# A change to a kernel

A Trainium2 kernel in Tile. Each change is traced through the code before it is run; then its result is given, and at the end why.

## The inputs

From the reference program:

~~~python
D_MODEL = 1024
BATCH = 1
SEQ = 2048
DEPTH = 1
EPS = 1e-6
N_HEADS_ATT = 8
N_KV_HEADS = 2
HEAD_DIM_ATT = 64
GROUP_SIZE = N_HEADS_ATT // N_KV_HEADS
WINDOW = 128
BLOCK = 128
N_HEADS_M = 4
HEAD_DIM_M = 128
CHUNK = 128
CONV_WIDTH = 3
ATT_Q = N_HEADS_ATT * HEAD_DIM_ATT
ATT_KV = N_KV_HEADS * HEAD_DIM_ATT
M_W = N_HEADS_M * HEAD_DIM_M
MIX_WIDTH = ATT_Q + M_W
N_GATES = 4 * N_HEADS_M
IN_SIZES = [ATT_Q, ATT_KV, ATT_KV, M_W, M_W, M_W, M_W, N_GATES]
IN_COLS = int(sum(IN_SIZES))
IN_SPLITS = [int(s) for s in np.cumsum(IN_SIZES)[:-1]]
D_FF = ((8 * D_MODEL // 3 + 255) // 256) * 256
N_MOD = 6
kernel_name = "hymba_style_attn_mlstm_encoder_layer"
_drawn_inputs = setup_inputs
def setup_inputs(seed: int = 0) -> dict:
    key = jax.random.key(seed)
    ks = jax.random.split(key, 20)
    nrm = lambda k, shape, scale: jax.random.normal(k, shape, jnp.float32) * scale
    gain = lambda k, shape: 1.0 + 0.02 * jax.random.normal(k, shape, jnp.float32)
    fb = jnp.linspace(3.0, 6.0, N_HEADS_M, dtype=jnp.float32)
    b_gates = jnp.concatenate([
        nrm(ks[8], (DEPTH, N_HEADS_M), 0.1),
        fb + nrm(ks[9], (DEPTH, N_HEADS_M), 0.1),
        nrm(ks[10], (DEPTH, N_HEADS_M), 0.1),
        fb + nrm(ks[11], (DEPTH, N_HEADS_M), 0.1),
    ], axis=-1)
    return {
        "x": nrm(ks[0], (BATCH, SEQ, D_MODEL), 1.0),
        "c": nrm(ks[1], (BATCH, D_MODEL), 1.0),
        "w_mod": nrm(ks[2], (DEPTH, D_MODEL, N_MOD * D_MODEL), D_MODEL ** -0.5),
        "b_mod": nrm(ks[3], (DEPTH, N_MOD * D_MODEL), 0.02),
        "g_norm1": gain(ks[4], (DEPTH, D_MODEL)),
        "w_in": nrm(ks[5], (DEPTH, D_MODEL, IN_COLS), D_MODEL ** -0.5),
        "conv_w": nrm(ks[6], (DEPTH, CONV_WIDTH, 2 * M_W), CONV_WIDTH ** -0.5),
        "conv_b": nrm(ks[7], (DEPTH, 2 * M_W), 0.02),
        "b_gates": b_gates,
        "sink": nrm(ks[12], (DEPTH, N_HEADS_ATT), 0.5),
        "g_attn_out": gain(ks[13], (DEPTH, ATT_Q)),
        "g_mlstm_out": gain(ks[14], (DEPTH, M_W)),
        "w_out": nrm(ks[15], (DEPTH, MIX_WIDTH, D_MODEL), MIX_WIDTH ** -0.5),
        "g_norm2": gain(ks[16], (DEPTH, D_MODEL)),
        "w_ffn_in": nrm(ks[17], (DEPTH, D_MODEL, 2 * D_FF), D_MODEL ** -0.5),
        "w_ffn_out": nrm(ks[18], (DEPTH, D_FF, D_MODEL), D_FF ** -0.5),
        "g_final": gain(ks[19], (D_MODEL,)),
    }
def setup_inputs(seed=0):
    import zlib
    import numpy as np
    out = dict(_drawn_inputs(seed))
    spreads = {}
    factors = {'g_norm1': 6.535,
     'conv_b': 200.0,
     'sink': 8.0,
     'g_attn_out': 63.798,
     'g_mlstm_out': 100.645,
     'g_norm2': 13.715,
     'g_final': 22.283}
    for name, (base, spread) in spreads.items():
        noise = np.random.default_rng([zlib.crc32(name.encode()), seed]).standard_normal(out[name].shape)
        drawn = base * np.exp(spread * noise) if base else spread * noise
        out[name] = __import__('jax').numpy.asarray(drawn.astype(out[name].dtype))
    for name, factor in factors.items():
        out[name] = (out[name] * factor).astype(out[name].dtype)
    return out
~~~

## The kernel

This version passes the check below. Parts that the changes do not touch are left out, as marked.

~~~python
import math
from collections import deque
from contextlib import ExitStack
from itertools import chain, islice
import concourse.bass as bass
import concourse.tile as tile
from concourse import mybir
from concourse.masks import make_identity
from concourse._compat import with_exitstack
F32 = mybir.dt.float32
F32R = mybir.dt.float32r
BF16 = mybir.dt.bfloat16
# ... lines 13 to 15 left out
MUL, ADD, SUB, MAX, MIN = ALU.mult, ALU.add, ALU.subtract, ALU.max, ALU.min
PSUM = bass.MemoryType.PSUM
DRAM = bass.MemoryType.DRAM
P = 128
T = 2048
D = 1024
KT = D // P
NT = T // P
NB = T // 512
DFF = 2816
HA, KV, HD = 8, 2, 64
HM = 4
# ... lines 28 to 31 left out
def hybrid_layer_kernel(
    ctx: ExitStack, tc: tile.TileContext,
    x, c, w_mod, b_mod, g_norm1, w_in, conv_w, conv_b, b_gates, sink,
    g_attn_out, g_mlstm_out, w_out, g_norm2, w_ffn_in, w_ffn_out, g_final, out,
):
    nc = tc.nc
    pe, dve, act, pool, sp = nc.tensor, nc.vector, nc.scalar, nc.gpsimd, nc.sync
# ... lines 39 to 41 left out
    cp = ctx.enter_context(tc.tile_pool(name="const", bufs=1))
    dp = ctx.enter_context(tc.tile_pool(name="dram", bufs=1, space=DRAM))
    pp = ctx.enter_context(tc.tile_pool(name="psum", bufs=2, space=PSUM))
    def bank(tag, name):
        return pp.tile([P, 512], F32, tag=tag, name=name, bufs={"g": 2, "a": 2, "b": 1, "c": 2, "d": 1}[tag])
    def mm3(o, lh, ll, rh, rl, first, last, skip=False):
        pe.matmul(o, lh, rh, start=first, stop=False, skip_group_check=skip)
        pe.matmul(o, lh, rl, start=False, stop=False, skip_group_check=skip)
        pe.matmul(o, ll, rh, start=False, stop=last, skip_group_check=skip)
    vst_d = dp.tile([T, KV, 2, HD], F32, name="vst_d")
    vaug_d = dp.tile([T, HM, 129], F32, name="vaug_d")
    qk_d = dp.tile([2, HM, NB, P, 512], F32, name="qk_d")
    qst_d = dp.tile([HA, P, T], F32, name="qst_d")
    kst_d = dp.tile([KV, 2, P, T], F32, name="kst_d")
# ... lines 56 to 63 left out
    ident = cp.tile([P, P], F32, name="ident")
    make_identity(nc, ident)
    ones_r = cp.tile([P, P], F32R, name="ones_r")
    dve.memset(ones_r.bitcast(F32), 1.0)
    ones = ones_r.bitcast(F32)
    cols = cp.tile([P, 112], F32, name="cols")
    sc_col = cp.tile([P, KT], F32, name="sc_col")
    mod = cp.tile([P, 6, KT], F32, name="mod")
    gs1 = cp.tile([P, KT], F32, name="gs1")
    gs2 = cp.tile([P, KT], F32, name="gs2")
    cvw = cp.tile([P, 3, KT], F32, name="cvw")
    cvb = cp.tile([P, KT], F32, name="cvb")
    gml = cp.tile([P, HM], F32, name="gml")
    O_G1, O_BM, O_G2, O_CB, O_CW, O_GA, O_GM, N_A, N_B = 0, 8, 56, 64, 72, 96, 100, 56, 48
    def rsqrt(pl, v, n, d, tag, bufs=2):
        vv, hh, yi, a = (pl.tile([P, n], dt, tag=tag + i, name=tag + i, bufs=bufs)
# ... lines 80 to 87 left out
        for _ in range(3):
# ... lines 89 to 94 left out
    def put_soon(k, f, *args):
        soon.append([k, f, args])
    def beat(k=1):
# ... lines 98 to 101 left out
        for _, f, args in sorted(due, key=lambda e: e[0]):
            f(*args)
    def pull(n=1):
        while n > 0:
# ... lines 106 to 108 left out
            elif next(fill[0], None) is None:
# ... lines 110 to 114 left out
        while any(f is g for f in fill):
            pull()
    def split(src, hi, lo):
        act.activation(hi, src, AF.Copy)
        dve.tensor_tensor(lo, src, hi.bitcast(F32), SUB)
    xs, s2s = ExitStack(), ExitStack()
    hp = ctx.enter_context(tc.tile_pool(name="big", bufs=1, side="left"))
    def big(i, name, shape=(P, 2, 512), dt=F32R):
        return hp.tile(list(shape), dt, tag=f"big{i}", name=name)
    class Kt:
        def __init__(self, n, name):
            self.t = [[big(8 * n + 4 * z + i, name) for i in range(4)] for z in range(2)]
# ... lines 127 to 129 left out
    def squares(pl, xt):
        ssq = pl.tile([P, 4], F32, tag="ssq", name="ssq")
        for i in range(4):
            square(pl, xt, i, ssq)
        return ssq
    def square(pl, xt, i, ssq):
        jk = pl.tile([P, D], BF16, tag="junk", name="junk", bufs=1)
        act.activation(jk, xt[i], AF.Square, accum_out=ssq[:, i:i + 1])
    def scaled(xt, r, on_act=False):
        for i in range(4):
            if on_act:
                act.activation(xt[i], xt[i], AF.Copy, scale=r[:, i:i + 1])
            else:
                dve.tensor_scalar(xt[i], xt[i], r[:, i:i + 1], None, MUL)
    def turned(t, xt, k, tag, gs, shift):
        ps = bank(tag, "trn")
        for i in range(4):
            pe.transpose(ps[:, i * P:(i + 1) * P], xt[i][:, k * P:(k + 1) * P], ident)
        act.activation(t, ps, AF.Identity, bias=shift[:, k:k + 1], scale=gs[:, k:k + 1])
    def turned_split(pl, xt, k, gs, shift, dst):
        t = pl.tile([P, 512], F32, tag="ntmp", name="ntmp", bufs=2)
        turned(t, xt, k, "bd"[k % 2], gs, shift)
        dve.tensor_copy(dst(0, k), t)
        dve.tensor_tensor(dst(1, k), t, dst(0, k).bitcast(F32), SUB)
    wm_slots = deque(range(8, 16))
    def load_mod(m, z):
        r = []
        for k in range(0, KT, 2):
            w = big(wm_slots[0], "wmod", (P, 2, 512), F32)
            wm_slots.rotate(-1)
            sp.dma_start(w, w_mod[k * P:(k + 2) * P, m * D + z * 512:m * D + (z + 1) * 512]
# ... lines 161 to 195 stand in the diff
        wslots.rotate(-1)
        r = pl.tile([P, D], F32, tag="wraw", name="wraw", bufs=1)
        v = lambda t: t.rearrange("p (a b) -> p a b", a=KT)
        sp.dma_start(v(r), w_in[:, c0:c0 + P].rearrange("(k p) c -> p k c", p=P))
        yield None
        hi = pl.tile([P, D], F32R, tag=f"w{i}h", name="whi", bufs=1)
        lo = pl.tile([P, D], F32R, tag=f"w{i}l", name="wlo", bufs=1)
        act.activation(hi, r, AF.Copy)
        for u in range(4):
            q = slice(u * 256, (u + 1) * 256)
            pool.tensor_tensor(lo[:, q], r[:, q], hi[:, q].bitcast(F32), SUB)
            yield v(hi), v(lo)
    def proj_cols(c0):
        *_, w = cols_steps(c0)
        return w
    ready, coming = deque(), deque()
    def next_cols():
        w = ready.popleft()
        if coming and not ready:
            g = cols_steps(coming.popleft())
            put_soon(6, next, g)
            for u in range(3):
                put_soon(40 + 5 * u, next, g)
            put_soon(55, lambda: ready.append(next(g)))
        return w
    maskb = cp.tile([P, 2, P], F32, name="maskb")
    s1 = xs.enter_context(tc.tile_pool(name="sx", bufs=2, side="left", reuse_waits="tile"))
    with tc.tile_pool(name="sw", bufs=2, side="right", reuse_waits="tile") as sw:
        hand, pre = ExitStack(), ExitStack()
        others = {getattr(mybir.EngineType, e) for e in ("DVE", "Activation", "Pool", "SP")}
        hand.enter_context(tc.manual_schedule(engines={mybir.EngineType.PE}))
# ... lines 227 to 233 stand in the diff
            r = []
            for i in range(4):
                t = (big(20 + 4 * n + i, "xt", (P, D), F32) if n in (1, 2) else
                     s1.tile([P, D], F32, tag="x4", name="xt", bufs=4))
                sp.dma_start(t, x[(4 * n + i) * P:(4 * n + i + 1) * P, :])
                r.append(t)
            return r
        xts = [load_x(0)]
        wm = {(m, 0): load_mod(m, 0) for m in (1, 0)}
        ps = bank("a", "colps")
        pe.transpose(ps[:, :KT], c8, ident[:KT, :KT])
        cc8 = s1.tile([P, KT], F32, name="cc8", bufs=1)
        th = s1.tile([P, KT], F32, name="th", bufs=1)
        dve.tensor_copy(cc8, ps[:, :KT])
# ... lines 248 to 253 stand in the diff
            dve.tensor_copy(cols[:, o:o + n], ps[:, :n])
        columns_of(0, 0, N_A)
        dve.memset(maskb, 0.0)
        pool.affine_select(maskb[:, 0, :], maskb[:, 0, :], pattern=[[1, P]], compare_op=ALU.is_ge,
                           fill=NEG, base=0, channel_multiplier=-1)
# ... lines 259 to 265 stand in the diff
        BD = (slice(0, 4), slice(4, 8))
        def scales(z):
            dve.scalar_tensor_tensor(gs1[:, BD[z]], mod[:, 1, BD[z]], 1.0, cols[:, O_G1 + 4 * z:O_G1 + 4 * z + 4], ADD, MUL)
        def load_nat(z):
            w4 = w_in[z * 512:(z + 1) * 512].rearrange("(k p) c -> p k c", p=P)
            r = [big(16 + 4 * z, "wnr", (P, 4, 144), F32)] + [big(17 + 4 * z + i, "wnr", (P, 2, 512), F32) for i in range(2)]
            sp.dma_start(r[0][:, :, 0:128], w4[:, :, C_VA:C_VA + 128])
            sp.dma_start(r[0][:, :, 128:144], w4[:, :, C_G:C_G + 16])
            for i in range(2):
                sp.dma_start(r[1 + i], w4[:, 2 * i:2 * i + 2, C_VM:C_VM + 512])
            return r
# ... lines 277 to 286 stand in the diff
        def nat_lo(k):
            dve.tensor_tensor(wl[:, k, 144:], nat_part(k), wh[:, k, 144:].bitcast(F32), SUB)
        def norm1(n, xt):
            hT.append(Kt(n, f"hT{n}"))
            if n > 1:
                scaled(xt, rsqrt(s1, ssq2 if n == 2 else squares(s1, xt), 4, D, "rs"))
            yield True
            for k in range(KT):
                turned_split(s1, xt, k, gs1, mod[:, 0, :], hT[n])
                yield True
        wrow = deque(["big24", "big25", "big26", "big27"])
        def mod_row(m):
            for z in range(2):
                acc = sw.tile([P, 512], F32, tag="macc", name="macc", bufs=1)
                if m == 2:
                    br = s1.tile([1, 512], F32, tag="mrow", name="brow", bufs=1)
                    sp.dma_start(br, b_mod[:, m * D + z * 512:m * D + (z + 1) * 512])
                for k in range(0, KT, 2):
                    w = (hp if "b" in wrow[0] else sw if "m" in wrow[0] else wp).tile([P, 2, 512], F32, tag=wrow[0], name="wmod", bufs=1)
# ... lines 306 to 308 left out
                    for i in range(2):
                        if k + i == 0:
                            dve.tensor_scalar(acc, w[:, 0, :], sc_col[:, 0:1], None, MUL)
                        else:
                            dve.scalar_tensor_tensor(acc, w[:, i, :], sc_col[:, k + i:k + i + 1], acc, MUL, ADD)
                hi = sw.tile([P, 512], F32R, tag="macch", name="macch", bufs=1)
                lo = sw.tile([P, 512], F32R, tag="maccl", name="maccl", bufs=1)
                split(acc, hi, lo)
                yield True
                ps = bank("c", "modrow")
# ... lines 319 to 321 left out
                    dve.tensor_tensor(br, ps[:1, :], br, ADD)
                    sp.dma_start(gate_d[0:1, z * 512:(z + 1) * 512], br)
                    continue
                row = sw.tile([P, 512], F32, tag="macch", name="mrow", bufs=1)
                act.activation(row, ps, AF.Copy)
                for k in range(4):
                    rk = row[:, k * P:(k + 1) * P]
                    dve.tensor_tensor_reduce(out=rk, in0=rk, in1=ident, op0=MUL, op1=ADD, scale=1.0, scalar=0.0,
                                             accum_out=mod[:, m, 4 * z + k:4 * z + k + 1])
            if m != 2:
                o = O_BM + m * KT
                dve.tensor_tensor(mod[:, m, :], mod[:, m, :], cols[:, o:o + KT], ADD)
        def nat_mm(n, i, pa, pv, ks):
            for o, cs in ((pa[:, :NA], slice(0, NA)), (pv[:, :NV], slice(NA, NA + NV))):
                for k in ks:
                    lh, ll = (hT[n](s, k, slice(i * P, (i + 1) * P)) for s in (0, 1))
                    mm3(o, lh, ll, wh[:, k, cs], wl[:, k, cs], k == 0, k == KT - 1)
# ... lines 339 to 351 stand in the diff
            tps[k] = ps = bank("bd"[k % 2], "trn")
            for i in range(4):
                pe.transpose(ps[:, i * P:(i + 1) * P], x0[i][:, k * P:(k + 1) * P], ident)
        def turn(k):
            t = s1.tile([P, 512], F32, tag="ntmp", name="ntmp", bufs=2)
            act.activation(t, tps.pop(k), AF.Identity, bias=mod[:, 0, k:k + 1], scale=gs1[:, k:k + 1])
            act.activation(h0(0, k), t, AF.Copy)
            tps[k] = t
        def low(k):
            dve.tensor_tensor(h0(1, k), tps.pop(k), h0(0, k).bitcast(F32), SUB)
# ... lines 362 to 466 stand in the diff
                w_first = proj_cols(C_KM)
            for i in range(4):
                tt = 4 * n + i
                if tt < 3:
                    pa, pv = ops[i]
                else:
                    pa, pv = bank("g", "pa"), bank("a", "pv")
                ev = EVERY[n][i]
                if tt == 7:
                    columns_of(1, N_A, N_B)
# ... lines 477 to 483 stand in the diff
                    deque(nrm, 0)
                    wrow = deque(["w1h", "w1l", "wm0", "wm1"])
                    xs.close()
# ... lines 487 to 493 stand in the diff
                dve.tensor_tensor(vs[:, :, 1, :], pav, vs[:, :, 0, :].bitcast(F32), SUB)
                dve.tensor_tensor(gn[:, :, :, :, tt], pa[:, 128:144].rearrange("p (d y h) -> p y d h", d=2, y=2), bgv, ADD)
# ... lines 496 to 505 stand in the diff
    rT, wT, eT, dec = (s2.tile([P, P], F32, name=n, bufs=1) for n in ("rT", "wT", "eT", "dec"))
    def proj_mm(ps, w, n):
        for k in range(KT):
            for i in range(3):
                pe.matmul(ps, w[i == 2][:, k, :], hT[n](i == 1, k), start=(k == 0 and i == 0),
                          stop=(k == KT - 1 and i == 2))
                yield True
    def conv_tile(j, h):
        w = next_cols()
        kk = j * HM + h
        w0, w1, w2 = (cvw[:, i, kk:kk + 1] for i in range(3))
        edge = s2.tile([P, 2 * NB], F32, tag="edge", name="edge")
        prev = None
        def sides(a, ps):
            dve.scalar_tensor_tensor(a[:, 1:], ps[:, :511], w0, a[:, 1:], MUL, ADD)
            dve.scalar_tensor_tensor(a[:, :511], ps[:, 1:], w2, a[:, :511], MUL, ADD)
# ... lines 522 to 526 left out
        for n in range(NB):
            ps = bank("g", "gps")
# ... lines 529 to 531 left out
            act.activation(edge[:, 2 * n:2 * n + 2], ps[:, 0:512:511], AF.Copy)
# ... lines 533 to 540 left out
    def qk_att(pl, tags, j):
        w = next_cols()
        for n in range(NB):
            ps = bank("g", "gps")
            yield from proj_mm(ps, w, n)
            ts = slice(n * 512, (n + 1) * 512)
            if tags is None:
                t = pl.tile([P, 2, 512], F32R, tag="mamm"[n % 2 * 2:][:2], name="qhl")
                hi, lo = t[:, 0], t[:, 1]
            else:
                hi = pl.tile([P, 512], F32R, tag=tags[0][0], name="qhi", bufs=tags[0][1])
                lo = pl.tile([P, 512], F32R, tag=tags[1][0], name="qlo", bufs=tags[1][1])
            s = 0.125 if j < 4 else 1.0
            act.activation(hi, ps, AF.Copy, scale=s)
            put_soon(6, dve.scalar_tensor_tensor, lo, ps, s, hi.bitcast(F32), MUL, SUB)
            at = 8
            for i in range(2):
                rs = slice(i * 64, (i + 1) * 64)
                for y, t in enumerate((hi, lo)):
# ... lines 560 to 564 left out
    def o_tiles(heads, blocks, ws_):
        if not ws_:
            ws_.extend(proj_cols(C_OM + h * P) for h in heads)
        for n in blocks:
            for h, w in zip(heads, ws_):
                ps = bank("g", "gps")
                yield from proj_mm(ps, w, n)
                pl, tag = oslots[0]
                oslots.rotate(-1)
                t = pl.tile([P, 512] if tag == "oth" else [P, 2, 512], F32, tag=tag, name="oth", bufs=1)
# ... lines 575 to 583 left out
    def load_v(h, n):
        va = s2.tile([P, 4, 129], F32, tag="mv", name="mv", bufs=2)
        sp.dma_start(va, vaug_d[n * 512:(n + 1) * 512, h, :].rearrange("(c p) d -> p c d", p=P))
        return va
# ... lines 588 to 593 left out
    def mlstm(h, nb, nf, last):
        DS = float(128 ** -0.5)
        row = lambda d, cc: d * 64 + h * NT + cc
        cb = s2.tile([P, NT, 129], F32, tag="cb", name="cb", bufs=1)
        eTv = eT.rearrange("p (d r) -> p d r", d=2)
        def load_bc(cc):
            bc = s2.tile([P, 4, P], F32, tag="bc", name="bc", bufs=3)
            sp.dma_start(bc.rearrange("p j t -> p (j t)"), bc_d[h, cc].rearrange("j t -> (j t)").partition_broadcast(P))
            return bc
        kns = {}
        def k_chunk(k_c, va_c, d, cc):
            kn = kns.get(cc)
            if kn is None:
                tp = bank("a", "ktp")
                pe.transpose(tp[:, :P], k_c, ident)
                kn = kns[cc] = s2.tile([P, P], F32, tag=f"kn{cc}", name="kn", bufs=1)
                act.activation(kn, tp[:, :P], AF.Copy)
            vw = s2.tile([P, 129], F32, tag="vw", name="vw", bufs=4)
            rr = row(d, cc)
            act.activation(vw, va_c, AF.Copy, scale=wT[:, rr:rr + 1])
            return kn, vw
        def kv_mm(kn, vw, tag="a"):
            kvp = bank(tag, "kvp")
# ... lines 617 to 622 left out
        def decays(cc):
            for d in range(2):
                rr = row(d, cc)
# ... lines 626 to 628 left out
        blk.update(last)
        for cc in list(range(NT - 1, 0, -1)) + [0, 0, 0]:
# ... lines 631 to 640 left out
            if cc:
                todo.append((cc, *k_chunk(blk[n][0][:, i * P:(i + 1) * P], blk[n][1][:, i, :], 1, cc)))
                pull(nb - nb // 2)
            if len(todo) > 2 or (todo and not cc):
# ... lines 645 to 648 left out
                else:
                    rr = row(1, c_)
# ... lines 651 to 657 left out
        def scores(cc):
# ... lines 659 to 661 left out
            qt, kt, va = blk[n]
            q_c, k_c, va_c = qt[:, i * P:(i + 1) * P], kt[:, i * P:(i + 1) * P], va[:, i, :]
            s = bank("bd"[cc % 2], "sps")
            pe.matmul(s[:, :P], k_c, q_c, start=True, stop=True)
            sc = s2.tile([P, 2, P], F32, tag="sc", name="sc")
            dve.scalar_tensor_tensor(sc, s[:, :P].unsqueeze(1).to_broadcast([P, 2, P]), DS, ngs.pop(cc), MUL, MUL)
            kv = k_chunk(k_c, va_c, 0, cc) if cc < NT - 1 else None
            qs = s2.tile([P, 2, P], F32, tag="qs", name="qs")
            pool.tensor_tensor(qs, q_c.unsqueeze(1).to_broadcast([P, 2, P]), bcs.pop(cc)[:, 2:4, :], MUL)
# ... lines 671 to 677 left out
        def state(cc, kv):
# ... lines 679 to 683 left out
            else:
                rr = row(0, cc)
                dve.scalar_tensor_tensor(cn, cf, dec[:, rr:rr + 1], kvp[:, :129], MUL, ADD)
        def products(cc, sc, qs, va_c):
            n, i = divmod(cc, 4)
            num = bank("c", "num").rearrange("p (d w) -> p d w", d=2)
# ... lines 690 to 697 left out
            hst, ssq = out_[n]
# ... lines 699 to 705 left out
            put_soon(4, lambda: act.activation(jk, hst[:, i, :], AF.Square, accum_out=ssq[:, i:i + 1]))
            if i == 3:
                put_soon(8, scaled_rows, hst, ssq)
                later.append([10 if n == NB - 1 and h + 1 < HM else 5, lambda: store(n, hst)])
        def scaled_rows(hst, ssq):
            r = rsqrt(s2, ssq, 4, P, "mr")
            pool.tensor_tensor(hst, hst, r.unsqueeze(2).to_broadcast([P, 4, P]), MUL)
        def store(n, hst):
            tp = bank("a", "htp")
            for i in range(4):
                pe.transpose(tp[:, i * P:(i + 1) * P], hst[:, i, :], ident)
            og = s2.tile([P, 512], F32, tag="og", name="og", bufs=1)
            act.activation(og, tp, AF.Copy, scale=gml[:, h:h + 1])
            put_soon(4, sp.dma_start, mxm_d[n, :, :, h], og.rearrange("p (c t) -> p c t", c=4))
        for cc in range(NT + 1):
            tick()
            if cc == NT - 3 and h + 1 < HM:
                last = load_last(h + 1)
# ... lines 724 to 733 left out
        return last
    def att_loads(bi, kv):
        k0, k1 = max(0, bi - 1), min(NT - 1, bi + 1)
        nk = k1 - k0 + 1
        ks = slice(k0 * P, (k1 + 1) * P)
# ... lines 739 to 741 left out
        sp.dma_start(kk[:, :, :nk * P].bitcast(F32), kst_d[kv, :, :, ks].rearrange("z p t -> p z t"))
        v = s3.tile([P, 3, P], F32R, tag="av", name="av", bufs=4)
        sp.dma_start(v[:, :nk, :].bitcast(F32), vst_d[ks, kv].rearrange("(n p) z d -> p n (z d)", p=P))
        return bi, kv, nk, (k0 - bi + 1) * P, q, kk, v
    class Unit:
# ... lines 747 to 752 left out
        def score(self, g):
            h, NK = self.kv * 4 + g, self.NK
            s = bank("abaa"[g], "as")
# ... lines 756 to 762 left out
            self.p.append(p)
        def normalize(self, alone):
# ... lines 765 to 769 left out
            for g in range(4):
                p = self.p[g][:, :self.NK]
                if alone and g % 2:
                    act.activation(p, p, AF.Copy, scale=dn[:, g:g + 1])
                else:
                    pool.tensor_scalar(p, p, dn[:, g:g + 1], 0.0, MUL, ADD)
        def transpose(self, i):
            if i >= self.nk:
                return
            tp = bank("bcc"[i], "atp")
            for g in range(4):
                pe.transpose(tp[:, g * P:(g + 1) * P], self.p[g][:, i * P:(i + 1) * P], ident)
# ... lines 782 to 784 left out
            self.pt.append((hi, lo))
        def values(self, i):
            if i >= self.nk:
                return
            if i == 0:
                self.o = bank("d", "ao")
# ... lines 791 to 793 left out
            if i == self.nk - 1:
                t = s3.tile([64, 512], F32, tag="at", name="at")
                act.activation(t, self.o[64:128, :], AF.Copy)
# ... lines 797 to 801 left out
    def gt(name, w=1):
        t = gbig[:, next(free), :P]
        return t if w == 1 else t[:, :w]
    def gates():
        ps = bank("c", "gps")
        gnf = gn.rearrange("p y d h c -> p y (d h c)")
        for y in range(2):
            pe.transpose(ps[:, y * P:(y + 1) * P], gnf[:, y, :], ident)
# ... lines 810 to 815 left out
        act.activation(fg, ps[:, P:2 * P], AF.Copy)
        act.activation(ig, ps[:, :P], AF.Copy)
# ... lines 818 to 835 left out
        dve.tensor_tensor_scan(b[lo_], ones[lo_], l[lo_], 0.0, MUL, ADD)
        dve.tensor_tensor_scan(b[hi_, ::-1], ones[hi_, ::-1], l[hi_, ::-1], 0.0, MUL, ADD)
        yield 36
        dve.tensor_reduce(out=pick, in_=ident.rearrange("p (q c) -> p q c", c=NT), axis=mybir.AxisListType.X, op=ADD)
        for sl, o in ((lo_, spot[lo_]), (hi_, spot[hi_, ::-1])):
            dve.tensor_reduce(out=o, in_=ident[sl].rearrange("p (q c) -> p c q", c=NT), axis=mybir.AxisListType.X, op=ADD)
        dve.tensor_copy(rowm, ident[:8, :8].unsqueeze(2).to_broadcast([8, 8, NT]))
# ... lines 843 to 851 left out
        ps = bank("c", "rps")
# ... lines 853 to 864 left out
        dve.tensor_tensor(rx, rowm, rw[:, 2].unsqueeze(1).to_broadcast([8, 8, NT]), MUL)
        yield 102
        ps = bank("c", "cps")
        pe.matmul(ps[:, :2 * NT], rowm.rearrange("q r c -> q (r c)"), rw[:, :2].rearrange("q j c -> q (j c)"), start=True, stop=True)
        pe.matmul(ps[:, P:2 * P], ones[:8, :], rx.rearrange("q r c -> q (r c)"), start=True, stop=True)
# ... lines 870 to 874 left out
        act.activation(dec[:, :64], ps[:, P:P + 64], AF.Copy)
        act.activation(q4(dec[:, 64:])[:, :, ::-1], q4(ps[:, P + 64:2 * P]), AF.Copy)
# ... lines 877 to 890 left out
        ps = bank("c", "gps2")
        for j, s in enumerate((r, wr, em)):
            pe.transpose(ps[:, j * P:(j + 1) * P], s, ident)
        for j, o in enumerate((rT, wT, eT)):
# ... lines 895 to 901 left out
    def w_out_gate(c_):
        gb = (wp.tile([P, 2, 256], F32, tag="oth", name="gb", bufs=1) if c_ else
              s2.tile([P, 2, 256], F32, tag="og", name="gb", bufs=1))
        for m in range(2):
            sp.dma_start(gb[:, m, :], gate_d[0, m * 512 + c_ * 256:m * 512 + (c_ + 1) * 256].partition_broadcast(P))
        return gb
    def w_out_ops():
        at_ = [(c_, k) for c_ in range(2) for k in range(4)]
        ready, gb = deque([w_out_load(*at_[0])]), [w_out_gate(0)]
        ready.append(w_out_load(*at_[1]))
        gb.append(w_out_gate(1))
        out_ = ()
        for n, (c_, k) in enumerate(at_):
# ... lines 915 to 925 left out
            if 0 < n < len(at_) - 1:
                ready.append(w_out_load(*at_[n + 1]))
# ... lines 928 to 943 left out
    due = [0, next(steps[1])]
# ... lines 945 to 952 left out
    for i in range(2 * 96 + 60):
        for j, g in enumerate(steps):
            while due[j] <= i:
                due[j] = next(g)
        if i == 150:
            t = s2.tile([P, 512], F32, tag="og", name="mqk", bufs=1)
            sp.dma_start(t, qk_d[1, 0, NB - 1])
            last = {NB - 1: (t, load_v(0, NB - 1))}
        if i == 222:
            last[NB - 2] = load_qk(0, 1, NB - 2), load_v(0, NB - 2)
# ... lines 963 to 965 left out
    first = [qk_att(s2, tags2, j) for j in (4, 0, 1, 2)]
    fill.extend(first)
    def o_first():
        yield from o_tiles((0,), range(NB), [next_cols()])
    fill.append(o_first())
    oslots.append((wp, "oth"))
    for h in range(HM):
# ... lines 973 to 975 left out
        last = mlstm(h, 3, 11, last)
    for _ in range(6):
        tick()
        pull(5)
    for g in first:
        finish_fill(g)
    win.close()
    assert len(fill) == 1 and not later
    s2s.close()
# ... lines 985 to 990 left out
    sp.dma_start(skb, sink[0].partition_broadcast(P))
# ... lines 992 to 1003 left out
    TO = [4 * n + i for n in BO for i in range(4)]
# ... lines 1005 to 1008 left out
    def start_wo(u):
        hl = [[big(4 * u + 2 * z + i, "wo") for i in range(2)] for z in range(2)]
        wo.append(hl)
        for i in range(2):
            sp.dma_start(hl[1][i].bitcast(F32), wo_d[u, 2 * i:2 * i + 2].rearrange("k p t -> p k t"))
    def finish_wo(u):
        for hi, lo in zip(*wo[u]):
            act.activation(hi, lo.bitcast(F32), AF.Copy)
            dve.tensor_tensor(lo, lo.bitcast(F32), hi.bitcast(F32), SUB)
    class Pair:
        def __init__(self, p):
            self.tt = TO[2 * p]
            self.pl = m1 if p % 2 else mx if p else w0
            self.ops, self.order = {}, deque((0, 1, 4, 3, 2, 5, 6) if p else range(7))
        def load_a(self):
            self.a = self.pl.tile([P, 2, 4, P], F32, tag="ma", name="ma", bufs=1)
            sp.dma_start(self.a.rearrange("p i k t -> p (i k) t"),
                         mxa_d.rearrange("n (k p) t -> (n k) p t", p=P)[4 * self.tt:4 * self.tt + 8].rearrange("a p t -> p a t"))
        def load_m(self):
            self.m = self.pl.tile([P, 2, 4, P], F32, tag="mm", name="mm", bufs=1)
            sp.dma_start(self.m, mxm_d[self.tt // 4, :, self.tt % 4:self.tt % 4 + 2])
        def load_gate(self):
            self.og = wp.tile([P, 2, 4, P], F32, tag="wraw", name="og", bufs=1)
            sp.dma_start(self.og, og_d[self.tt // 4, :, self.tt % 4:self.tt % 4 + 2])
        def square(self, i, sq):
            act.activation(sq, self.a[:, i], AF.Square)
            pool.tensor_tensor(sq[:, 0:2], sq[:, 0:2], sq[:, 2:4], ADD)
            pool.tensor_tensor(sq[:, 0], sq[:, 0], sq[:, 1], ADD)
        def diagonal(self, r, dg):
            self.dg = dg
            for i in range(2):
                dve.tensor_scalar(dg[:, i], ident, r[:, i:i + 1], None, MUL)
        def scale(self):
            rb = bank("c", "arb")[:, :256].rearrange("p (i t) -> p i t", i=2)
            for i in range(2):
                pe.matmul(rb[:, i], ones, self.dg[:, i], start=True, stop=True)
            self.a11, self.a21, self.a12, self.a22 = (t[:, i].rearrange("p k t -> p (k t)") for t in (self.a, self.m) for i in range(2))
            self.s2, self.t1, self.t4 = None, self.a11, self.a12
            for k in range(4):
                dve.scalar_tensor_tensor(self.a[:, :, k], self.a[:, :, k], cols[:, O_GA + k:O_GA + k + 1], rb, MUL, MUL)
# ... lines 1049 to 1054 left out
        def s1(self):
# ... lines 1056 to 1058 left out
        def hi(self):
# ... lines 1060 to 1062 left out
            act.activation(self.ops[u][:, 0, :], self.f, AF.Copy)
# ... lines 1064 to 1069 left out
    def columns(ps, i, sq):
        pe.matmul(ps[:, i:i + 1], sq[:, 0], ones[:, 0:1], start=True, stop=True)
# ... lines 1072 to 1097 left out
    order = [(bi, kv) for kv in range(KV) for bi in range(NT)]
# ... lines 1099 to 1101 left out
    for s_ in range(len(order) + 2):
# ... lines 1103 to 1115 left out
        if s_ + 2 < len(order):
            ahead.append(att_loads(*order[s_ + 2]))
# ... lines 1118 to 1125 left out
        if s_ > 20:
            next(chain0, None)
# ... lines 1128 to 1130 left out
    assert next(chain0, None) is None and len(wo) == 2
    finish_wo(0)
    finish_wo(1)
    s3s.close()
    mx = mxs.enter_context(tc.tile_pool(name="mx", bufs=2, side="right", reuse_waits="tile"))
    mring = deque([(mx, "m0"), (mx, "m1")] + [(wp, f"w{i}{z}") for i in (1, 0) for z in "hl"]
                  + [(hp, f"big{i}") for i in range(28, 32)])
    oslots.append((mx, "mm"))
    def mring_tile(name):
        pl, tag = mring[0]
        mring.rotate(-1)
        return pl.tile([P, 2, 512], F32R, tag=tag, name=name, bufs=1)
    def load_xr(tt):
        xr = mx.tile([P, D], F32, tag="xr", name="xr", bufs=5)
        sp.dma_start(xr, x[tt * P:(tt + 1) * P, :])
# ... lines 1146 to 1150 left out
    def out_proj(pr, xr, after):
        M0, M1 = slice(0, 512), slice(512, 1024)
        b1, b2, b5 = bank("g", "ops"), bank("c", "ops"), bank("a", "ops")
        for u, (ps, first, i, m) in enumerate(((b1, True, 0, M0), (b2, True, 0, M0), (b1, False, 0, M1), (b5, True, 1, M1),
                                               (b1, False, 1, M1), (b5, False, 0, M1), (b1, False, 1, M0))):
            w, (hi, lo) = pr.ops[u], wo[u]
            for k in range(4):
                ks = slice(k * P, (k + 1) * P)
                mm3(ps, w[:, 0, ks], w[:, 1, ks], hi[k // 2][:, k % 2, :], lo[k // 2][:, k % 2, :],
                    first and k == 0, k == 3, True)
                if k == 3:
                    dve.tensor_tensor(xr[i][:, m], xr[i][:, m], ps, ADD)
                    if u > 4:
                        i = u - 5
                        sp.dma_start(x1_d[(pr.tt + i) * P:(pr.tt + i + 1) * P, :], xr[i])
# ... lines 1166 to 1171 left out
    xr = [load_xr(nxt.tt)]
    sq = w1.tile([P, 2, 4, P], F32, tag="msq", name="msq", bufs=1)
    for i in range(2):
        nx2.square(i, sq[:, i])
    pull(8)
    ps = bank("a", "aps")
    for i in range(2):
        pe.matmul(ps[:, i:i + 1], nxt.t[:, 2 + i], ones[:, 0:1], start=True, stop=True)
# ... lines 1180 to 1192 left out
    nxt.s1()
# ... lines 1194 to 1202 left out
    xr.append(load_xr(nxt.tt + 1))
# ... lines 1204 to 1207 left out
    nx2.s1()
# ... lines 1209 to 1211 left out
    for _ in range(2):
        nxt.both()
    for hi, lo in zip(*wo[4]):
        act.activation(hi, lo.bitcast(F32), AF.Copy)
# ... lines 1216 to 1219 left out
    class Rows:
        def __init__(self, p, xr):
            self.xr, self.z, self.cs = xr, p // 2, slice(p % 2 * 256, p % 2 * 256 + 256)
            self.ssq = xd.tile([P, 2], F32, tag="ssq", name="ssq")
            self.t, self.n = [], 0
        def square(self, i):
            jk = xd.tile([P, D], BF16, tag="junk", name="junk", bufs=1)
            act.activation(jk, self.xr[i], AF.Square, accum_out=self.ssq[:, i:i + 1])
# ... lines 1228 to 1236 left out
        def turn(self, k):
            t = self.new()
            ps = bank("bd"[self.n % 2], "trn")
            self.n += 1
            for j in range(4):
                pe.transpose(ps[:, j * P:(j + 1) * P], self.xr[j % 2][:, (k + j // 2) * P:(k + j // 2 + 1) * P], ident)
            for j in range(2):
                act.activation(t[:, j * 256:j * 256 + 256], ps[:, j * 256:j * 256 + 256], AF.Identity,
                               bias=mod[:, 3, k + j:k + j + 1], scale=gs2[:, k + j:k + j + 1])
            return t
# ... lines 1247 to 1283 left out
    def norm2(hh, z, tags, lead):
# ... lines 1285 to 1290 left out
        for _ in range(lead):
            yield True
        ssq = xp.tile([P, 4], F32, tag="ssq", name="ssq")
# ... lines 1294 to 1341 left out
    def ring_tile(name, shape=(P, 2, 512)):
        pl, tag = ring[0]
        ring.rotate(-1)
        return pools[pl].tile(list(shape), F32R, tag=tag, name=name, bufs=1)
# ... lines 1346 to 1359 left out
    def weights(raw, early=False, add=pool):
        g, a21, a22 = raw
        a11, a12 = g[:, :512], g[:, 512:]
        ws_ = {}
        def part(n, f):
            t = ws_[n] = ring_tile(n)
            act.activation(t[:, 0, :], f, AF.Copy)
            dve.tensor_tensor(t[:, 1, :], f, t[:, 0, :].bitcast(F32), SUB)
# ... lines 1368 to 1386 left out
        yield [ws_[n] for n in ("A11", "A12", "S2", "S1", "S3", "S4", "A22")]
# ... lines 1388 to 1392 left out
    for p in range(NPR):
        cur, nxt, nx2, xr0 = nxt, nx2, nx3, xr
        prev, rows, at = rows, None, 8 + int(bool(put_off)) if p else 20
        after = lambda u: None
# ... lines 1397 to 1406 left out
        for i in range(28):
# ... lines 1408 to 1422 left out
            if p == 0:
# ... lines 1424 to 1431 left out
                if i == 22:
                    w0s.close()
                    xd = xds.enter_context(tc.tile_pool(name="xd", bufs=2, side="left", reuse_waits="tile"))
# ... lines 1435 to 1481 left out
    xp = ctx.enter_context(tc.tile_pool(name="xp", bufs=2, side="left", reuse_waits="tile"))
    with tc.tile_pool(name="ff", bufs=1, side="right", reuse_waits="tile") as ff:
        NJ = DFF // P
        def ot(name, shape=(P, 512), dt=F32):
# ... lines 1486 to 1493 left out
        def pair(hh, j, ws_, hop, after=lambda u: None, then=lambda u: None, turn=False):
            add = dve if turn else pool
            def prod(u, ps, first=False):
                w, (hi, lo) = ws_[u], hop[u]
                for k in range(4):
                    ks = slice(k * P, (k + 1) * P)
# ... lines 1500 to 1562 left out
        def gate2():
            row = lambda n, dt=F32: ff.tile([P, D], dt, tag="xt", name=n, bufs=4)
            wr, acc, br = [row("wmod") for _ in range(2)], row("macc"), row("brow")
# ... lines 1566 to 1594 left out
        for n, (hh, j) in enumerate(units[:-1]):
            ws_, turn = nxt_w, n == NJ - 1
# ... lines 1597 to 1628 left out
        def from_ring(rg, name, shape):
            pl, tag = rg[0]
            rg.rotate(-1)
            return pools[pl].tile(list(shape), F32R, tag=tag, name=name, bufs=4 if tag == "xt" else 1)
# ... lines 1633 to 1669 left out
        def op_w(u, k):
            x0, x1_, y = (W2[b].get(k) for b in range(3))
# ... lines 1672 to 1717 left out
        def load_gfb():
            for m in range(2):
                gfb.append(ff.tile([P, 512], F32, tag="sf", name="gfb", bufs=2))
# ... lines 1721 to 1738 left out
        def square(z, m, o):
            jk = xp.tile([P, D], BF16, tag="junk", name="junk", bufs=1)
            act.activation(jk[:, M[m]], z[:, M[m]], AF.Square, accum_out=o)
        def row1(i):
            tt = TO[8 * (i // 4) + 4 + i % 4]
# ... lines 1744 to 1746 left out
            ssq = xp.tile([P, 2], F32, tag="fssq", name="fssq")
# ... lines 1748 to 1761 left out
        def evac(u, i, ps):
            if u == "A11":
                ra.append(big(16 + i, "ra", (P, D), F32))
            if u == "S3":
                rb.append(big(24 + i, "rb", (P, D), F32) if i < 4 else ff.tile([P, D], F32, tag="xt", name="rb", bufs=4))
# ... lines 1767 to 1776 left out
            else:
                row0_half(i, 0, ps)
                tt = TO[8 * (i // 4) + i % 4]
# ... lines 1780 to 1827 left out
def kernel(**inputs):
# ... lines 1829 to 1835 left out
    for name in _INS:
        a = _np.ascontiguousarray(inputs[name])
        arrays[f"in_{name}_dram"] = a
        args.append(nc.dram_tensor(f"in_{name}_dram", a.shape, _mybir.dt.from_np(a.dtype), kind="ExternalInput").ap())
    for i, (shape, dtype) in enumerate(_OUTS):
        dt = _mybir.dt.from_np(_np.dtype(dtype))
        args.append(nc.dram_tensor(f"out_{i}_dram", shape, dt, kind="ExternalOutput").ap())
# ... lines 1843 to 1847 left out
~~~

## The check

Each version is built for the chip and then run in the instruction-level simulator with its race detector on. The run must end, and the outputs must be finite and agree with the reference within bounds. A version can fail by a data race, a semaphore race, a deadlock, NaN or inf, wrong values, a read of memory that it has not written, or a refusal by the build. The simulator fills memory that was never written with NaN and refuses most reads of bytes that still belong to an earlier tile. Tile gives a tile its slot at its first write; tiles of one tag take their slots in the order in which the code first writes them, while other ready work may be reordered; a deadlock over slots is found when the kernel is built.

## Change 1, to the kernel above

~~~diff
--- before.py
+++ after.py
@@ -161,35 +161,17 @@
                          .rearrange("(k p) c -> p k c", p=P))
             r.append(w)
         return r
-    def mod_sum(pl, m, z, ws_, n_pe):
-        acc = pl.tile([P, 512], F32, tag="macc", name="macc")
-        for k in range(n_pe, KT):
-            w = ws_[k // 2][:, k % 2, :]
-            if k == n_pe:
-                dve.tensor_scalar(acc, w, sc_col[:, k:k + 1], None, MUL)
-            else:
-                dve.scalar_tensor_tensor(acc, w, sc_col[:, k:k + 1], acc, MUL, ADD)
-        yield True
-        if n_pe:
-            ps = bank("b", "modrow")
-            for k in range(n_pe):
-                pe.matmul(ps[:1, :], sc_col[:, k:k + 1], ws_[k // 2][:, k % 2, :], start=k == 0, stop=False)
-            pe.matmul(ps[:1, :], ones[:, 0:1], acc, start=False, stop=True)
-            row = pl.tile([1, 512], F32, tag="mrow", name="mrow", bufs=1)
-            act.activation(row, ps[:1, :], AF.Copy)
-            ps = bank("c", "modps")
-            for k in range(4):
-                pe.matmul(ps[:, k:k + 1], row[:, k * P:(k + 1) * P], ones[:1, 0:1], start=True, stop=True)
-        else:
-            ps = bank("g", "modps")
-            for k in range(4):
-                pe.matmul(ps[:, k:k + 1], acc[:, k * P:(k + 1) * P], ones[:, 0:1], start=True, stop=True)
-        yield True
-        mod_bias(m, z, ps)
-        yield True
+    NC = (96, 64)
+    def by_col(ps, w, rhs, first, last):
+        nc = rhs.shape[-1]
+        for j in range(4):
+            pe.matmul(ps[:, j * nc:(j + 1) * nc], w[:, j * P:(j + 1) * P], rhs, start=first and j == 0, stop=last,
+                      skip_group_check=True)
     def mod_bias(m, z, ps):
         o = O_BM + m * KT + 4 * z
-        dve.tensor_tensor(mod[:, m, 4 * z:4 * z + 4], ps[:, :4], cols[:, o:o + 4], ADD)
+        nc = NC[z]
+        v = ps[:, :4 * nc].rearrange("p (j n) -> p j n", n=nc)[:, :, 0]
+        dve.tensor_tensor(mod[:, m, 4 * z:4 * z + 4], v, cols[:, o:o + 4], ADD)
     wslots = deque()
     def cols_steps(c0):
         pl, i = wslots[0]
@@ -227,7 +209,7 @@
         pre.enter_context(tc.manual_schedule(engines=others))
         c8 = s1.tile([8, P], F32, name="c8", bufs=1)
         rows = [s1.tile([n, P], F32, name="rows", bufs=1) for n in (N_A, N_B)]
-        sp.dma_start(c8, c.rearrange("o (a b) -> (o a) b", b=P))
+        act.dma_start(c8, c.rearrange("o (a b) -> (o a) b", b=P))
         for src, o, n in ((g_norm1, O_G1, 8), (b_mod, O_BM, 48)):
             act.dma_start(rows[0][o:o + n, :], src.rearrange("o (a b) -> (o a) b", b=P))
         def load_x(n):
@@ -248,6 +230,8 @@
         act.activation(th, cc8, AF.Tanh, scale=0.5)
         dve.scalar_tensor_tensor(sc_col, th, 1.0, cc8, ADD, MUL)
         dve.tensor_scalar(sc_col, sc_col, 0.5, None, MUL)
+        scb = big(7, "scb", (P, KT, NC[0]), F32)
+        pool.tensor_copy(scb, sc_col.unsqueeze(2).to_broadcast([P, KT, NC[0]]))
         def columns_of(z, o, n):
             ps = bank("ad"[z], "colps")
             pe.transpose(ps[:, :n], rows[z], ident[:n, :n])
@@ -259,7 +243,6 @@
         pool.affine_select(maskb[:, 1, :], maskb[:, 1, :], pattern=[[-1, P]], compare_op=ALU.is_ge,
                            fill=NEG, base=0, channel_multiplier=1)
         bg = sw.tile([P, 16], F32, name="bg", bufs=1)
-        act.dma_start(bg, b_gates[0].partition_broadcast(P))
         NA, NV = 272, 384
         wh = sw.tile([P, KT, NA + NV], F32R, name="wnh", bufs=1)
         wl = sw.tile([P, KT, NA + NV], F32R, name="wnl", bufs=1)
@@ -277,10 +260,12 @@
         def nat_part(k):
             r = wn[k // 4]
             return r[1 + k % 4 // 2][:, k % 2]
-        def nat_hi(z):
-            act.activation(wh[:, BD[z], :144], wn[z][0], AF.Copy)
-            for k in range(4 * z, 4 * z + 4):
-                act.activation(wh[:, k, 144:], nat_part(k), AF.Copy)
+        def nat_hi(z, ks=range(-1, 4)):
+            for k in ks:
+                if k < 0:
+                    act.activation(wh[:, BD[z], :144], wn[z][0], AF.Copy)
+                else:
+                    act.activation(wh[:, 4 * z + k, 144:], nat_part(4 * z + k), AF.Copy)
         def small_lo(z):
             ks = BD[z]
             dve.tensor_tensor(wl[:, ks, :144], wn[z][0], wh[:, ks, :144].bitcast(F32), SUB)
@@ -339,13 +324,13 @@
                     yield True
         wn = [load_nat(0)]
         wm[1, 1] = load_mod(1, 1)
+        wm[0, 1] = load_mod(0, 1)
         wn.append(load_nat(1))
-        wm[0, 1] = load_mod(0, 1)
         xts += [load_x(1), load_x(2)]
+        sp.dma_start(bg, b_gates[0].partition_broadcast(P))
         for src, o, n in ((g_norm2, O_G2, 8), (conv_b, O_CB, 8), (conv_w[0], O_CW, 24), (g_attn_out, O_GA, 4), (g_mlstm_out, O_GM, 4)):
             sp.dma_start(rows[1][o - N_A:o - N_A + n, :], src.rearrange("o (a b) -> (o a) b", b=P))
         hT.append(Kt(0, "hT0"))
-        ms = {m: mod_sum(s1, m, 0, wm[m, 0], 4 * m) for m in (1, 0)}
         x0, h0 = xts[0], hT[0]
         tps = {}
         def trn(k):
@@ -362,105 +347,120 @@
         def prods(k, tiles):
             for i in tiles:
                 deque(nat_mm(0, i, *ops[i], (k,)), 0)
-        def part_sum(acc, m, ks):
+        accs = {}
+        def part(m, z, *ks):
             for k in ks:
-                w = wm[m, 1][k // 2][:, k % 2, :]
-                if k == 0:
+                w = wm[m, z][k // 2][:, k % 2, :]
+                if (m, z) not in accs:
+                    accs[m, z] = acc = s1.tile([P, 512], F32, tag="macc", name="macc")
                     dve.tensor_scalar(acc, w, sc_col[:, k:k + 1], None, MUL)
                 else:
+                    acc = accs[m, z]
                     dve.scalar_tensor_tensor(acc, w, sc_col[:, k:k + 1], acc, MUL, ADD)
-        def by_col(acc):
-            ps = bank("d", "modps")
-            for k in range(4):
-                pe.matmul(ps[:, k:k + 1], acc[:, k * P:(k + 1) * P], ones[:, 0:1], start=True, stop=True)
-            return ps
+        def wide(ps, m, z, ks, first=True):
+            for k in ks:
+                by_col(ps, wm[m, z][k // 2][:, k % 2, :], scb[:, k, :NC[z]], first and k == ks[0], False)
+        def total(ps, m, z):
+            by_col(ps, accs[m, z], ones[:, :NC[z]], False, True)
+        def warm(n, src):
+            for _ in range(n):
+                pe.matmul(wps[:, :P], ident, src, start=True, stop=True)
+        wps = bank("c", "warm")
         ssq = squares(s1, x0)
+        warm(5, x0[3][:, :P])
         r = rsqrt(s1, ssq, 4, D, "rs")
-        next(ms[1])
+        pm = {m: bank("g", "modps") for m in (1, 0)}
         scaled(x0, r, True)
-        next(ms[0])
-        next(ms[1])
+        wide(pm[1], 1, 0, (0, 1, 2, 3))
+        part(1, 0, 4, 5, 6, 7)
+        total(pm[1], 1, 0)
+        part(0, 0, 0, 1)
         trn(0)
         trn(1)
-        nat_hi(0)
-        next(ms[0])
-        next(ms[1])
+        mod_bias(1, 0, pm[1])
+        wide(pm[0], 0, 0, (2, 3))
+        part(0, 0, 4, 5, 6)
+        wide(pm[0], 0, 0, (7,), False)
+        nat_hi(0, (-1,))
+        total(pm[0], 0, 0)
+        mod_bias(0, 0, pm[0])
+        scales(0)
         small_lo(0)
+        warm(8, ones)
+        nat_hi(0, (0,))
+        turn(0)
         nat_lo(0)
-        next(ms[0])
-        scales(0)
+        low(0)
+        nat_hi(0, (1,))
+        turn(1)
         nat_lo(1)
-        nat_lo(2)
+        low(1)
         ops = {i: (bank("gga"[i], "pa"), bank("acc"[i], "pv")) for i in range(3)}
-        acc = [s1.tile([P, 512], F32, tag="macc", name="macc") for _ in range(2)]
-        turn(0)
-        low(0)
-        nat_lo(3)
         trn(2)
         prods(0, (0,))
-        turn(1)
-        low(1)
-        part_sum(acc[0], 1, (0,))
+        nat_hi(0, (2, 3))
+        part(1, 1, 0, 1)
         trn(3)
         prods(0, (1, 2))
         turn(2)
+        nat_lo(2)
         low(2)
-        part_sum(acc[0], 1, (1, 2))
+        part(1, 1, 2, 3)
         prods(1, (0,))
+        turn(3)
+        nat_lo(3)
+        low(3)
         trn(4)
         prods(1, (1, 2))
-        turn(3)
-        low(3)
-        part_sum(acc[0], 1, range(3, KT))
+        part(1, 1, 4, 5)
         prods(2, range(3))
+        ps = bank("d", "modps")
+        ps = [ps[:, 256 * m:256 * m + 256] for m in range(2)]
+        wide(ps[1], 1, 1, (6, 7))
+        total(ps[1], 1, 1)
+        part(0, 1, *range(6))
+        mod_bias(1, 1, ps[1])
+        wide(ps[0], 0, 1, (6, 7))
+        total(ps[0], 0, 1)
         nat_hi(1)
-        ssq1, ssq2 = (s1.tile([P, 4], F32, tag="ssq", name="ssq") for _ in range(2))
-        for i in range(3):
-            square(s1, xts[1], i, ssq1)
-        ps = by_col(acc[0])
-        part_sum(acc[1], 0, range(4))
-        mod_bias(1, 1, ps)
-        prods(3, range(2))
-        part_sum(acc[1], 0, range(4, KT))
-        ps = by_col(acc[1])
-        prods(3, (2,))
         small_lo(1)
         nat_lo(4)
-        mod_bias(0, 1, ps)
+        mod_bias(0, 1, ps[0])
         scales(1)
+        prods(3, range(3))
+        ssq1, ssq2 = (s1.tile([P, 4], F32, tag="ssq", name="ssq") for _ in range(2))
+        square(s1, xts[1], 0, ssq1)
+        turn(4)
         trn(5)
-        turn(4)
+        low(4)
         nat_lo(5)
-        low(4)
         prods(4, (0,))
+        turn(5)
         trn(6)
+        low(5)
+        square(s1, xts[1], 1, ssq1)
+        nat_lo(6)
+        prods(4, (1, 2))
+        turn(6)
+        trn(7)
+        low(6)
+        nat_lo(7)
+        square(s1, xts[1], 2, ssq1)
+        prods(5, range(3))
         square(s1, xts[1], 3, ssq1)
-        turn(5)
-        nat_lo(6)
-        low(5)
-        prods(4, (1, 2))
-        trn(7)
-        nat_lo(7)
+        turn(7)
+        prods(6, range(3))
         r1 = rsqrt(s1, ssq1, 4, D, "rs")
-        turn(6)
-        low(6)
-        turn(7)
         low(7)
         scaled(xts[1], r1)
-        prods(5, range(3))
-        for i in range(4):
-            square(s1, xts[2], i, ssq2)
-        pre.close()
         gn = cp.tile([P, 2, 2, HM, NT], F32, name="gn")
         bgv = bg.rearrange("p (d y h) -> p y d h", d=2, y=2)
         vecs = iter(())
-        EVERY = ((0, 0, 0, 2), (8, 8, 8, 8), (2, 0, 0, 0), (0, 0, 0, 0))
+        EVERY = ((0, 0, 0, 2), (0, 6, 5, 5), (2, 0, 0, 0), (0, 0, 0, 0))
         for n in range(NB):
             if n + 1 < NB:
                 nrm = norm1(n + 1, xts[n + 1])
                 next(nrm)
-            if n == 0:
-                xts.append(load_x(3))
             if n == 1:
                 vecs = mod_row(2)
             if n + 1 == NB:
@@ -477,7 +477,7 @@
                     dve.tensor_scalar(cvw, cols[:, O_CW:O_CW + 24].rearrange("p (j k) -> p j k", j=3), 0.5, None, MUL)
                     dve.tensor_scalar(cvb, cols[:, O_CB:O_CB + KT], 0.5, None, MUL)
                     dve.tensor_scalar(gml, cols[:, O_GM:O_GM + HM], 0.5, None, MUL)
-                for j, _ in enumerate(nat_mm(n, i, pa, pv, range(6 if tt < 3 else 0, KT))):
+                for j, _ in enumerate(nat_mm(n, i, pa, pv, range(7 if tt < 3 else 0, KT))):
                     if ev and j % ev == ev - 1:
                         next(nrm, None)
                 if tt == 8:
@@ -487,7 +487,7 @@
                     wp = ctx.enter_context(tc.tile_pool(name="w", bufs=1, side="left", reuse_waits="tile"))
                     wslots.extend([(wp, 0), (wp, 1)])
                     vecs = chain.from_iterable(mod_row(m) for m in (3, 4))
-                vs = sw.tile([P, KV, 2, HD], F32R, tag="vs", name="vs", bufs=1)
+                vs = sw.tile([P, KV, 2, HD], F32R, tag="vs", name="vs")
                 va = sw.tile([P, HM, 129], F32, tag="va", name="va")
                 pav = pa[:, :128].rearrange("p (k d) -> p k d", k=KV)
                 act.activation(vs[:, :, 0, :], pav, AF.Copy)
@@ -496,10 +496,15 @@
                 act.activation(va[:, 0, :128], pa[:, 144:272], AF.Copy)
                 act.activation(va[:, 1:, :128], pv[:, :384].rearrange("p (h d) -> p h d", d=128), AF.Copy)
                 pool.memset(va[:, :, 128:129], 1.0)
+                sp.dma_start(vst_d[tt * P:(tt + 1) * P], vs.bitcast(F32))
+                sp.dma_start(vaug_d[tt * P:(tt + 1) * P], va)
                 if tt < 9 or tt % 2 == 0:
                     next(vecs, None)
-                sp.dma_start(vst_d[tt * P:(tt + 1) * P], vs.bitcast(F32))
-                sp.dma_start(vaug_d[tt * P:(tt + 1) * P], va)
+                if tt == 3:
+                    xts.append(load_x(3))
+                    for j in range(4):
+                        square(s1, xts[2], j, ssq2)
+                    pre.close()
         deque(vecs, 0)
         dve.scalar_tensor_tensor(gs2, mod[:, 4, :], 1.0, cols[:, O_G2:O_G2 + KT], ADD, MUL)
     s2 = s2s.enter_context(tc.tile_pool(name="s2", bufs=2, side="right", reuse_waits="tile"))
~~~

### Trace

1. Hunks in order.
 - `mod_sum` goes. `NC`, `by_col` and a new `mod_bias` arrive: PSUM columns `j*nc`, `nc` 96 or 64.
 - The `c8` load moves from SP to ACT.
 - New `scb` in tag `big7`, F32 [128, 8, 96], written by Pool.
 - `bg` moves from the ACT queue to SP. `nat_hi` gains a list of pieces.
 - `load_mod(0, 1)` moves ahead of `load_nat(1)`.
 - The opening schedule is rewritten: `part`, `wide`, `total`, `warm`, banks g/g, c, d; `macc` in `s1`.
 - `EVERY[1]` changes; `load_x(3)`, the `ssq2` squares and `pre.close()` move to tt 3.
 - The tail range becomes 7; `vs` goes from 1 to 2 buffers; the `vst_d`/`vaug_d` stores precede `next(vecs)`.

2. Is the product right? `by_col` has `w[:, j*P:(j+1)*P]` stationary, [128, 128], and `rhs` moving, [128, nc]. Output column n of block j is sum over p of w[p, j*128+m]*sc_col[p], the same for all n since `scb` repeats `sc_col`. `total` adds acc.T @ ones. `mod_bias` takes column 0 of each block, a [128, 4] view for mod[:, m, 4z:4z+4]. It has one PSUM input (`v`) with `cols` in SBUF, which VectorE may do. Widths: 4*96 = 384 and 4*64 = 256 columns, within one bank of 512.

3. Is every k counted once? (1,0): `wide` 0-3, `part` 4-7. (0,0): `part` 0,1, `wide` 2,3, `part` 4,5,6, `wide` 7 with `first` False. (1,1): `part` 0,1 / 2,3 / 4,5, `wide` 6,7. (0,1): `part` 0-5, `wide` 6,7. Each has eight terms and one `total`. The first `part` per key initialises acc through `tensor_scalar`, so no unwritten acc is read.

4. Do the four blocks' accumulation bits hold? `start=first and j == 0`: the Trainium skill's PSUM page states that `first_mm` clears the bits of the whole 2 KiB bank over the written quadrants, and that later matmuls overwrite where clear and add where set. Block 0 starts, blocks 1-3 find clear bits and overwrite, and later k add. `pm[1]` and `pm[0]` are separate g banks.
 In bank d the halves share a bank: ps[1] is columns 256-511, ps[0] is 0-255. `wide(ps[0], ...)` starts again and clears ps[1]'s bits, but `total(ps[1], 1, 1)` came earlier, so nothing is added there again and its data stays.

5. Do PE and VectorE meet in bank d? `mod_bias(1, 1, ps[1])` reads between `total(ps[1])` and `wide(ps[0])`. Tile serializes two engines on one bank of a tensor, so PE waits for the VectorE read. VectorE reaches it after `part(0, 1, *range(6))`, which needs only the `wm[0, 1]` loads and a macc slot. No cycle.

6. Slot `big7`: does hT0 overwrite `scb`? `Kt(0)` uses 8*0+4*1+3 = 7 for the low part of k 6,7. Its first write is `low(6)`. The last `scb` reader is `wide(ps[0], 0, 1, (6, 7))`, several lines earlier, so the slot wait is on work already traced. Size 8*96*4 = 3072 B inside 4096 B. The Pool copy writes all 8*96 before any `wide` through a tracked dependency.

7. macc, two slots: tiles (1,0), (0,0), (1,1), (0,1). The third is first written after `total(pm[1], 1, 0)`, the fourth after `total(pm[0], 0, 0)`. Both totals precede in the trace.

8. Could SP block itself? Slots: wm(1,0) 8-11, wm(0,0) 12-15, wm(1,1) 8-11, wm(0,1) 12-15. On SP, wm(0,1) waits for all readers of wm(0,0); behind it now sit `load_nat(1)`, x tiles 1 and 2, `bg` and `rows[1]`. Readers of wm(0,0) need `sc_col`, `scb`, acc and earlier PE work: `warm` (x0[3]), `wide(pm[1])`, `trn(0)`, `trn(1)`. VectorE before `part(0, 0, 4, 5, 6)` runs `mod_bias(1, 0)`, using `cols` from rows[0], on ACT's queue. `nat_hi(0, (-1,))` on ACT uses `wn[0]`, queued ahead. Nothing needs the blocked loads. It drains.

9. PSUM slots. Bank c: `wps` takes one; pv of ops[1] and ops[2] follow, and the last `warm(8, ones)` precedes their first writes. Bank g: pm tiles are read by both `mod_bias` calls before `prods(0, (0,))`. Banks b and d for `trn`: trn(2) follows turn(0), trn(3) turn(1), trn(4) turn(2); modps in d follows turn(3); trn(5) follows `mod_bias(0, 1)`; trn(6) turn(4), trn(7) turn(5). In every case the prior reader is traced first.

10. Do `prods` read written weights and halves?
 - k 0: hi pieces -1 and 0, `small_lo(0)`, `nat_lo(0)`, turn/low 0 come first. k 1: hi 1, lo 1, low(1).
 - k 2, 3: `nat_hi(0, (2, 3))`, nat_lo 2 and 3, low 2 and 3 all precede.
 - k 4: `nat_hi(1)`, `small_lo(1)`, nat_lo(4), low(4). k 5: low(5), nat_lo(5). k 6: low(6), nat_lo(6).
 - k 7 runs in the loop with range(7, 8), after low(7) and nat_lo(7). Seven prods over three tiles each plus the tail make eight.
 ntmp, two slots: turn(k) follows low(k-2) throughout.
 turn(0) needs `scales(0)` and mod 0, set just before; turn(4) follows `scales(1)`.

11. Norm cadence. The old (8,8,8,8) gave j = 7, 15, two per tile, so 16 yields and eight steps. The new (0,6,5,5): j = 5,11; 4,9,14; 4,9,14, again eight. n 0 with 2 at i=3 also gives eight. hT1 and hT2 are complete before their block.
 ssq2 is squared at the end of tt 3, before `next(nrm)` of n 1 runs `rsqrt` on it. Its slot reuses the x0 ssq, already consumed.

12. Moved loads. `load_x(3)` is issued at tt 3; x4 slots were last read by trn(7). The reader `norm1(3, xts[3])` starts at n 2. `bg` lands through SP before `gn` adds it, the read tracked by Tile. `pre.close()` later only keeps program order longer, and stores at tt 0-3 follow their evacuations. Pool's `memset` on `va` precedes its store too.

13. Space: the only visible growth is 1 KiB for the second `vs`; `scb` sits inside an existing slot. The full total depends on lines left out.
 Names: `nc` is shadowed only inside `by_col` and `mod_bias`, neither of which issues through the outer `nc`.

14. The riskiest new access is the second `start` in bank d over a half that VectorE reads. It closes with `mod_bias(1, 1, ps[1])` standing before `wide(ps[0], 0, 1, (6, 7))`, on a finished group. No step left an open fault, so the forecast is a pass, with residual doubt over space and unseen lines.

Verdict before the run: it passes the check (chance of passing: 85 in 100).

### Result

The version passed the check.

## Why change 1 passed

A near version deadlocked:

~~~text
DeadlockException: Deadlock detected!
Tile modps_433 (needed by I-454, InstMatmult from kernel.py::167) is waiting for a slot of tag 'c' of pool 'psum' (bufs=2); all of that tag's slots are held by pv_341, pv_343.
Tile wmod_908 (needed by I-909, InstDMACopy from kernel.py::290) is waiting for a slot of tag 'big24' of pool 'big' (bufs=1); all of that tag's slots are held by xt_189.
Tile wmod_912 (needed by I-913, InstDMACopy from kernel.py::290) is waiting for a slot of tag 'big25' of pool 'big' (bufs=1); all of that tag's slots are held by xt_191.
[cut]
~~~

From that version to this one:

~~~diff
--- before.py
+++ after.py
@@ -162,12 +162,14 @@
             r.append(w)
         return r
-    NC = 96
+    NC = (96, 64)
     def by_col(ps, w, rhs, first, last):
+        nc = rhs.shape[-1]
         for j in range(4):
-            pe.matmul(ps[:, j * NC:(j + 1) * NC], w[:, j * P:(j + 1) * P], rhs, start=first and j == 0, stop=last,
+            pe.matmul(ps[:, j * nc:(j + 1) * nc], w[:, j * P:(j + 1) * P], rhs, start=first and j == 0, stop=last,
                       skip_group_check=True)
     def mod_bias(m, z, ps):
         o = O_BM + m * KT + 4 * z
-        v = ps[:, :4 * NC].rearrange("p (j n) -> p j n", n=NC)[:, :, 0]
+        nc = NC[z]
+        v = ps[:, :4 * nc].rearrange("p (j n) -> p j n", n=nc)[:, :, 0]
         dve.tensor_tensor(mod[:, m, 4 * z:4 * z + 4], v, cols[:, o:o + 4], ADD)
     wslots = deque()
@@ -229,6 +231,6 @@
         dve.scalar_tensor_tensor(sc_col, th, 1.0, cc8, ADD, MUL)
         dve.tensor_scalar(sc_col, sc_col, 0.5, None, MUL)
-        scb = big(7, "scb", (P, KT, NC), F32)
-        pool.tensor_copy(scb, sc_col.unsqueeze(2).to_broadcast([P, KT, NC]))
+        scb = big(7, "scb", (P, KT, NC[0]), F32)
+        pool.tensor_copy(scb, sc_col.unsqueeze(2).to_broadcast([P, KT, NC[0]]))
         def columns_of(z, o, n):
             ps = bank("ad"[z], "colps")
@@ -358,7 +360,7 @@
         def wide(ps, m, z, ks, first=True):
             for k in ks:
-                by_col(ps, wm[m, z][k // 2][:, k % 2, :], scb[:, k, :], first and k == ks[0], False)
+                by_col(ps, wm[m, z][k // 2][:, k % 2, :], scb[:, k, :NC[z]], first and k == ks[0], False)
         def total(ps, m, z):
-            by_col(ps, accs[m, z], ones[:, :NC], False, True)
+            by_col(ps, accs[m, z], ones[:, :NC[z]], False, True)
         def warm(n, src):
             for _ in range(n):
@@ -413,5 +415,6 @@
         part(1, 1, 4, 5)
         prods(2, range(3))
-        ps = {m: bank("d" if m else "c", "modps") for m in (1, 0)}
+        ps = bank("d", "modps")
+        ps = [ps[:, 256 * m:256 * m + 256] for m in range(2)]
         wide(ps[1], 1, 1, (6, 7))
         total(ps[1], 1, 1)
~~~

The likeliest place to break was the PSUM slot for the z = 1 modulation sums. `bank("acc"[i], "pv")` gives `ops[1]` and `ops[2]` both slots of tag c, and `prods(0, (1, 2))` has already filled them. Both stay held until the tile loop evacuates them, after the k = 7 products.

The near version asked for a third: `bank("d" if m else "c", "modps")`. Its message says `modps_433`, needed by an `InstMatmult`, waits on tag 'c' held by `pv_341` and `pv_343`. PE is in `manual_schedule`, so those matmuls stand before the remaining products, and pv is freed only by the evacuations after those. The `wmod` waits on big24 and big25 are likely consequences.

This version takes one d tile, `ps = bank("d", "modps")`, split into 256-column halves. Width had to fall: two sums of 4*96 = 384 need 768 columns, two of 4*64 = 256 fill 512 exactly. The d slot is free after `turn(3)`, and `trn(5)` reuses it after `mod_bias(0, 1, ps[0])`. Sharing is sound because `total(ps[1], 1, 1)` precedes the second `start`, which, by the Trainium skill's PSUM page, clears bits and not data. The deciding slot rule comes from the code and the message.

On a chip. No chip run of this version is shown, and a pass in the simulator leaves that open.

The trace in hindsight. The forecast was right. Step 9 decided it: it put modps in d between `turn(3)` and `trn(5)`, with pv of `ops[1]` and `ops[2]` in c. Steps 4 and 5 closed the shared bank, and step 14 named that sharing as the riskiest access. Step 9 did not say that c stays full until the evacuations, which is the near version's fault. Recounts hold: 384 and 256 columns, eight terms per sum, 3072 of 4096 bytes, eight norm steps. Step 13 left the space total open because lines are left out; the pass settles that for the build.

To carry over. When a change adds a PSUM tile between accumulation steps on a manually scheduled PE, count which tag slots are held by unfinished groups whose release waits on later work of that engine. If two sums share one bank instead, check that their widths fit and that the first is finished before the second's `start`.
